# A change to a kernel

A Trainium2 kernel in raw Bass. Each change is traced through the code before it is run; then its result is given, and at the end why.

## The inputs

From the reference program:

~~~python
D_MODEL = 1024
BATCH = 1
SEQ = 256
DEPTH = 2
CTX_LEN = 256
GRID_W = 64
HEAD_DIM = 64
SSM_WIDTH = 512
SSM_GROUP = 16
SSM_GROUPS = SSM_WIDTH // SSM_GROUP
SSM_STATE = 64
DT_MIN = 0.001
DT_MAX = 0.1
GQA_HEADS = 8
GQA_KV_HEADS = 2
GQA_WIDTH = GQA_HEADS * HEAD_DIM
GQA_KV_WIDTH = GQA_KV_HEADS * HEAD_DIM
NA_HEADS = 8
NA_WIDTH = NA_HEADS * HEAD_DIM
NA_WIN_H = 8
NA_WIN_W = 16
Q_BLOCK = 128
ROPE_BASE = 10000.0
N_BRANCH = 3
IN_WIDTHS = (SSM_WIDTH, GQA_WIDTH, GQA_KV_WIDTH, GQA_KV_WIDTH, NA_WIDTH, NA_WIDTH, NA_WIDTH, N_BRANCH * D_MODEL)
IN_WIDTH = sum(IN_WIDTHS)
N_EXPERTS = 16
N_EXPERT_GROUPS = 4
EXPERTS_PER_GROUP = N_EXPERTS // N_EXPERT_GROUPS
TOP_K = 2
EXPERT_FF = 512
NORM_EPS = 1e-6
kernel_name = "hybrid_s5_gqa_natten_moe_dit"
~~~

The reference program's inputs, by name, type and shape:

~~~text
x: float32 [1, 256, 1024]
c: float32 [1, 1024]
ctx: float32 [1, 256, 1024]
c_ctx: float32 [1024]
w_mod: float32 [2, 1024, 6144]
b_mod: float32 [2, 6144]
norm1_g: float32 [2, 1024]
norm2_g: float32 [2, 1024]
w_in: float32 [2, 1024, 5888]
ssm_lam_re: float32 [2, 2, 32, 64]
ssm_lam_im: float32 [2, 2, 32, 64]
ssm_log_dt: float32 [2, 2, 32]
ssm_b_re: float32 [2, 2, 32, 64, 16]
ssm_b_im: float32 [2, 2, 32, 64, 16]
ssm_c_re: float32 [2, 2, 32, 16, 64]
ssm_c_im: float32 [2, 2, 32, 16, 64]
ssm_d: float32 [2, 512]
ssm_w_glu: float32 [2, 512, 512]
gqa_q_norm_g: float32 [2, 64]
gqa_k_norm_g: float32 [2, 64]
na_rpb: float32 [2, 8, 15, 31]
w_branch: float32 [2, 3, 512, 1024]
w_out: float32 [2, 1024, 1024]
router_w: float32 [1024, 16]
router_b: float32 [16]
moe_w_gate: float32 [2, 16, 1024, 512]
moe_w_up: float32 [2, 16, 1024, 512]
moe_w_down: float32 [2, 16, 512, 1024]
final_norm_g: float32 [1024]
~~~

## The kernel

This version passes the check below. Parts that the changes do not touch are left out, as marked.

~~~python
import math
from contextlib import ExitStack
import numpy as np
import concourse.bass as bass
from concourse import mybir
F32 = mybir.dt.float32
ALU = mybir.AluOpType
ACT = mybir.ActivationFunctionType
AX = mybir.AxisListType
P = 128
D = 1024
KD = D // P
CTX, LAT = 256, 256
NTOK = CTX + LAT
LAYERS = 2
GRID_W = 64
GRID_H = LAT // GRID_W
HD = 64
HEADS = 8
WID = 512
KW = WID // P
WIN_W = 16
RPB_ROWS, RPB_COLS = 15, 31
RPB_PAD = 2 * GRID_W - 1
NGRP, GRP, NST = 32, 16, 64
STEP = P // GRP
NCH = NTOK // STEP
NCC = CTX // STEP
GQ = 4
NQ = NGRP // GQ
NPOS = 2 * STEP + 1
NEXP, EGRP = 16, 4
KF = 4
EPS = 1e-6
FAR = 1e30
ROUND = 12582912.0
SLOT = 2048
RING = 6
S_MOD, S_U, S_QA, S_KV, S_QN, S_KN, S_VN, S_GLU, S_MIX, S_OUT, S_MOE = (
    0, 24, 26, 28, 29, 31, 33, 35, 36, 54, 58)
PER_LAYER = S_MOE + NEXP * RING
TURNS = NEXP // 2
BS = 64
def columns(*sizes):
    at, out = 0, {}
    for name, n in sizes:
        out[name] = slice(at, at + n)
        at += n
    return out, at
MISC, N_MISC = columns(("bmod", 48), ("n1", KD), ("n2", KD), ("qg", 1), ("kg", 1))
SSM, N_SSM = columns(("lre", NGRP), ("lim", NGRP), ("ldt", NGRP), ("bre", NGRP * GRP), ("bim", NGRP * GRP),
                     ("cre", NGRP * GRP), ("cim", NGRP * GRP))
CON, N_CON = columns(("ident", P), ("head_mean", P), ("model_mean", P), ("rot", P), ("cos", LAT), ("sin", LAT),
                     ("iota", NEXP), ("far_cols", GRID_W), ("rw", KD * NEXP), ("rb", NEXP), ("fg", KD),
                     ("c", 2 * KD))
LATE, N_LATE = columns(("before", P), ("slots", NTOK))
# ... lines 57 to 59 left out
PI_BELOW = 3.1415925
R_PICK, R_SLOT, R_SHARE = 0, 22, 23
BANKS = 4
def attention_units(layer):
    return [(br, i, half, q0, CTX if q0 < CTX else NTOK)
            for br in range(2) for i in range(KW) for half in range(2)
            for q0 in range(0 if layer == 0 else CTX, NTOK, P)]
def tile_jobs():
    names = []
    for l in range(LAYERS):
        names += [(l, "mod"), (l, "ms1")]
        names += [(l, "u", m) for m in range(KW)]
        for q in range(NQ):
# ... lines 73 to 88 left out
        names += [(l, "ms2"), (l, "rt")]
        names += [(l, "ht", t, n) for t in range(0 if l == 0 else CTX // P, NTOK // P) for n in range(2)]
        names += [(l, "rank")]
    names.append((LAYERS, "ms"))
    return {n: i for i, n in enumerate(names)}
JOB = tile_jobs()
class Link:
    def __init__(self, eng, sem):
        self.eng, self.sem, self.n = eng, sem, 0
    def __call__(self, ins, more=0):
        self.n += 1
        ins.then_inc(self.sem, 1)
        self.eng.wait_ge(self.sem, self.n + more)
def spread(ap, axis, n):
    v = ap.unsqueeze(axis)
    shape = list(v.shape)
    shape[axis] = n
    return v.broadcast_to(shape)
def backbone(nc, xT, wpack, misc, ssm, dskip, rpb, const, late, outT):
    ctx = ExitStack()
    with ctx:
        def sb(name, shape):
            return ctx.enter_context(nc.sbuf_tensor(name, shape, F32))
        def sem(name):
            return ctx.enter_context(nc.semaphore(name))
        def sems(name, n):
            return [sem(f"{name}{i}") for i in range(n)]
        u_dram = nc.dram_tensor("u_scratch", [WID, STEP, NCH], F32, kind="Internal").ap()
        y_dram = nc.dram_tensor("y_scratch", [WID, STEP, NCH], F32, kind="Internal").ap()
# ... lines 118 to 127 left out
        vn = sb("vn", [P, NTOK // P, WID])
        mod = sb("mod", [P, 6, KD, 2])
        amul = sb("amul", [P, 2, KD, 2])
        csil = sb("csil", [P, KD, 2])
# ... lines 132 to 137 left out
        tab = ctx.enter_context(nc.sbuf_tensor("tab", [P, 2 * NEXP + 1], mybir.dt.int32))
        ARENA = 20224
        arena = sb("arena", [P, ARENA])
        def cut(start, shape, parts=P):
            n = int(np.prod(shape))
            assert start + n <= ARENA, (start, shape)
            v = arena[0:parts, start:start + n]
            if len(shape) > 1:
                names = "abcd"[:len(shape)]
                v = v.rearrange(f"p ({' '.join(names)}) -> p {' '.join(names)}", **dict(zip(names, shape)))
            return v, start + n
# ... lines 149 to 164 left out
        ctmp, a2 = cut(a2, [GQ, NPOS, GRP])
        zs, a2 = cut(a2, [GQ, (NPOS - 2) * GRP], parts=GRP)
        tm, a2 = cut(a2, [2, GQ, P])
        dsk, a2 = cut(a2, [NGRP, GRP], parts=GRP)
        a3 = 0
        bo = [None] * 3
# ... lines 171 to 177 left out
        mg, _ = cut(a3, [KD, NTOK])
        sig, a6 = cut(a4, [2, NTOK])
        prod, a6 = cut(a6, [2, NTOK])
        lat_, _ = cut(a5 - 2 * KW * NTOK, [N_LATE])
        ht, a7 = cut(0, [NTOK // P, D])
        rt, a7 = cut(a7, [24, NTOK // P, NEXP])
        sel, a7 = cut(a7, [NTOK // P, BS])
        selw, a7 = cut(a7, [NTOK // P, BS])
        hs, a7 = cut(a7, [KD, BS])
        sg, a7 = cut(a7, [KF, BS])
        hid, a7 = cut(a7, [KF, BS])
        yT, a7 = cut(a7, [KD, BS])
        ys, a7 = cut(a7, [D], parts=BS)
        sw, a7 = cut(a7, [NTOK], parts=BS)
        assert a7 <= a5 - 2 * KW * NTOK
        twin = [v[:].rearrange("p k n -> p (k n)") for v in (qa, qn, kn, vn)]
        twin += [arena[:, ARENA - k * SLOT:ARENA - (k - 1) * SLOT] for k in (2, 1)]
        tile_ps = ctx.enter_context(nc.psum_tensor("tile_ps", [P, BANKS, 512], F32))
        turn_ps = ctx.enter_context(nc.psum_tensor("turn_ps", [P, 2, 512], F32))
        out_ps = ctx.enter_context(nc.psum_tensor("out_ps", [P, 2, 512], F32))
        const_in = sem("const_in")
        slot_in = sems("slot_in", RING)
        slot_used = sem("slot_used")
        tile_full, tile_free = sems("tile_full", BANKS), sems("tile_free", BANKS)
        turn_full, turn_free = sems("turn_full", 2), sems("turn_free", 2)
        out_full, out_free = sems("out_full", 2), sems("out_free", 2)
# ... lines 204 to 215 left out
        gelu_done, glu_done, mix_done = sem("gelu_done"), sem("glu_done"), sem("mix_done")
        rl_done, re_done, chosen, route_done, late_in = (
            sem("rl_done"), sem("re_done"), sem("chosen"), sem("route_done"), sem("late_in"))
        twin_in = sems("twin_in", RING)
        per_block = lambda name: [sem(f"{name}_{l}") for l in range(LAYERS)]
        eq_done, sel_done = per_block("eq_done"), per_block("sel_done")
        gather_full, hs_done = per_block("gather_full"), per_block("hs_done")
        gu_full, sg_done, hid_done = per_block("gu_full"), per_block("sg_done"), per_block("hid_done")
        down_full, yT_done = per_block("down_full"), per_block("yT_done")
        yt_full, ys_done = per_block("yt_full"), per_block("ys_done")
        w_full, sw_done = per_block("w_full"), per_block("sw_done")
        add_full = [sems(f"add_full{l}_", 2) for l in range(LAYERS)]
        add_done = [sems(f"add_done{l}_", 2) for l in range(LAYERS)]
        fin_done, stored = sem("fin_done"), sem("stored")
        def c(name):
            return con[:, CON[name]]
        def s_(name):
            return sm[:, SSM[name]]
        def bank(job):
            return tile_ps[:, JOB[job] % BANKS, :]
        def wait_full(eng, job, beyond=0):
            n = JOB[job]
            eng.wait_ge(tile_full[n % BANKS], n // BANKS + 1 + beyond)
        def wait_taken(eng, job, beyond=0):
            n = JOB[job]
            eng.wait_ge(tile_free[n % BANKS], n // BANKS + 1 + beyond)
        def wait_bank(pe, job, beyond=0):
            n = JOB[job]
            if n >= BANKS:
                pe.wait_ge(tile_free[n % BANKS], n // BANKS + beyond)
        def full(job, ins):
            ins.then_inc(tile_full[JOB[job] % BANKS], 1)
        def free(job, ins):
            ins.then_inc(tile_free[JOB[job] % BANKS], 1)
        def static_loads(p):
            return (S_MOE - 1 - p) // RING + 1
        def loads_before(l, p):
            return l * (static_loads(p) + TURNS)
        def before(eng, e):
            return eng.value_load(tab[0:1, e:e + 1] if isinstance(e, int) else tab[0:1, bass.ds(e, 1)],
                                  min_val=0, max_val=NEXP + 2 * NTOK // BS)
        def each_block(eng, i, odd, body):
            base = before(eng, i * 2 + odd)
            count = eng.value_load(tab[0:1, bass.ds(i * 2 + (odd + NEXP + 1), 1)], min_val=1, max_val=NTOK // BS)
            with eng.Fori(0, count) as b:
                body(b, base + b)
        def wait_added(eng, l):
            total = before(eng, NEXP)
            for o in range(2):
                eng.wait_ge(add_done[l][o], total * 4 + 5)
        const_dram = const
        units = [attention_units(l) for l in range(LAYERS)]
        n_before = [0, len(units[0])]
        n_lat = [sum(u[0] == 1 and u[3] >= CTX for u in us) for us in units]
        LOADS = 4
        block = ctx.enter_context(nc.Block())
        @block.sync
        def _(sp):
            sp.dma_start(con[:], const_dram).then_inc(const_in, 16)
            sp.dma_start(mis[:], misc.rearrange("l p n -> p l n")).then_inc(const_in, 16)
            sp.dma_start(x[:], xT.rearrange("(k p) n -> p k n", p=P)).then_inc(const_in, 16)
            def load(dst, arrived, n):
                src = wpack[n] if isinstance(n, int) else wpack[bass.ds(n, 1)].rearrange("a p n -> (a p) n")
                sp.dma_start(dst, src).then_inc(arrived, 16)
            for l in range(LAYERS):
                first = l * PER_LAYER
                if l:
                    sp.wait_ge(down_full[l - 1], before(sp, NEXP - 1))
                for n in range(RING):
                    load(ring[:, n, :], slot_in[n], first + n)
                with sp.Fori(1, S_MOE // RING) as i:
                    for n in range(RING):
                        sp.wait_ge(slot_used, (i - 1) * RING + (l * S_MOE + n + 1))
                        load(ring[:, n, :], slot_in[n], i * RING + (first + n))
                for n in range(S_MOE // RING * RING, S_MOE):
                    sp.wait_ge(slot_used, l * S_MOE + n - RING + 1)
                    load(ring[:, n % RING, :], slot_in[n % RING], first + n)
                for n in range(RING):
                    held = (S_MOE - 1 - n) // RING * RING + n
                    sp.wait_ge(slot_used, l * S_MOE + held + 1)
                    load(ring[:, n, :], slot_in[n], first + S_MOE + n)
                for o in range(2):
                    sp.wait_ge(out_free[o], (l + 1) * KW)
                sp.wait_ge(glu_done, (l + 1) * KW)
                for n in range(RING):
                    load(twin[n], twin_in[n], first + S_MOE + RING + n)
                sp.wait_ge(route_done, l + 1)
                with sp.Fori(1, TURNS) as i:
                    for odd in range(2):
                        sp.wait_ge(down_full[l], before(sp, i * 2 + (odd - 1)))
                        for n in range(RING):
                            load(twin[n] if odd else ring[:, n, :], (twin_in if odd else slot_in)[n],
                                 i * (2 * RING) + (first + S_MOE + odd * RING + n))
            for m in range(KD):
                sp.wait_ge(fin_done, m + 1)
                sp.dma_start(outT[m * P:(m + 1) * P, :], h[:, m, CTX:]).then_inc(stored, 16)
            sp.wait_ge(stored, 16 * KD)
        @block.tensor
        def _(pe):
            def mm(out, lhsT, rhs, start=True, stop=True):
                return nc.tensor.matmul(out, lhsT, rhs, start=start, stop=stop)
            def slot(l, n, parts=KD):
                pe.wait_ge(slot_in[n % RING], 16 * (loads_before(l, n % RING) + n // RING + 1))
                return ring[:, n % RING, :].rearrange("p (k n) -> p k n", k=parts)
            def product(job, terms, out=None, release=0, begin=True, end=True):
                if begin:
                    wait_bank(pe, job)
                out = bank(job) if out is None else out
                for k, (lhsT, rhs) in enumerate(terms):
                    ins = mm(out, lhsT, rhs, k == 0, k == len(terms) - 1)
                    if k == 0 and release:
                        ins.then_inc(slot_used, release)
                if end:
                    full(job, ins)
            def mean_square(job, nn, c0, release=0):
                wait_bank(pe, job)
                for k in range(KD):
                    pe.wait_ge(sq_done, nn * KD + k + 1)
                    ins = mm(bank(job)[:, c0:], c("model_mean"), h[:, k, c0:], k == 0, k == KD - 1)
                    if k == 0 and release:
                        ins.then_inc(slot_used, release)
                full(job, ins)
            def project(job, w, m, src, c0, release=0):
                product(job, [(w[:, k, m * P:(m + 1) * P], src[:, k, c0:]) for k in range(w.shape[1])],
                        bank(job)[:, c0:], release)
            for l in range(LAYERS):
                c0 = 0 if l == 0 else CTX
                if l == 0:
                    pe.wait_ge(const_in, 48)
                    pe.wait_ge(csil_done, 1)
                job = (l, "mod")
                for n in range(24):
                    w = slot(l, S_MOD + n)
# ... lines 349 to 356 left out
                for q in range(NQ):
                    pe.wait_ge(wm_done, l * NQ + q + 1)
                    for r in range(2):
                        job = (l, "wt", q, r)
                        wait_bank(pe, job)
                        for g in range(GQ):
                            ins = nc.tensor.transpose(bank(job)[:, g * P:(g + 1) * P],
                                                      wm[:, r, g].rearrange("p j h -> p (j h)"), c("ident"))
                        full(job, ins)
                    job = (l, "st", q)
# ... lines 367 to 370 left out
                    for g in range(GQ):
                        for r in range(2):
                            ins = mm(bank(job)[:, (2 * g + r) * NCH:(2 * g + r + 1) * NCH], wt[:, r, g, :],
                                     ug[:, q * GQ + g, :])
                    full(job, ins)
# ... lines 376 to 401 left out
                for q in range(NQ + 1):
# ... lines 403 to 412 left out
                    if q:
# ... lines 414 to 417 left out
                        for g in range(GQ):
                            G = o * GQ + g
# ... lines 420 to 430 left out
                for n in range(len(us) + 3):
# ... lines 432 to 437 left out
                    if 2 <= n < len(us) + 2:
# ... lines 439 to 442 left out
                        for t in range(nk // P):
                            ins = nc.tensor.transpose(turn_ps[:, N % 2, t * P:(t + 1) * P],
                                                      probs[:, N % 3, t * P:(t + 1) * P], c("ident"))
                        ins.then_inc(turn_full[N % 2], 1)
                    if n >= 3:
                        N, (br, i, half, q0, nk) = n_before[l] + n - 3, us[n - 3]
                        O = (l * 2 + br) * KW + i
# ... lines 450 to 453 left out
                        for t in range(nk // P):
                            v = va[:, t, a:a + HD] if br == 0 else vn[:, t, i * P + a:i * P + a + HD]
                            ins = mm(out_ps[a:a + HD, O % 2, q0:q0 + P], v, pt[:, N % 2, t, :],
                                     t == 0, t == nk // P - 1)
                        if (half, q0) == (1, NTOK - P):
# ... lines 459 to 483 left out
                job = (l, "rt")
                tiles = range(c0 // P, NTOK // P)
                for t in tiles:
                    product(job, [(h[:, k, t * P:(t + 1) * P], c("rw")[:, k * NEXP:(k + 1) * NEXP]) for k in range(KD)],
                            bank(job)[:, t * NEXP:(t + 1) * NEXP], 0, t == tiles[0], t == tiles[-1])
                for t in tiles:
                    for n in range(2):
                        job = (l, "ht", t, n)
                        wait_bank(pe, job)
                        for k in range(4):
                            ins = nc.tensor.transpose(bank(job)[:, k * P:(k + 1) * P],
                                                      h[:, 4 * n + k, t * P:(t + 1) * P], c("ident"))
                        full(job, ins)
                pe.wait_ge(chosen, l + 1)
                pe.wait_ge(late_in, 16 * (l + 1))
                pick = rt[:, R_PICK]
                job = (l, "rank")
                for t in tiles:
                    product(job, [(c("model_mean"), pick[:, s]) for s in tiles if s < t] +
                            [(lat_[:, LATE["before"]], pick[:, t])],
                            bank(job)[:, t * NEXP:(t + 1) * NEXP], 0, t == tiles[0], False)
                product(job, [(c("model_mean"), pick[:, t]) for t in tiles], bank(job)[:, 64:64 + NEXP], 0, False)
                for j in [(l, "rank")] + [(l, "ht", t, n) for t in tiles for n in range(2)]:
                    wait_taken(pe, j)
                pe.wait_ge(route_done, l + 1)
                G, GU, DN, W = (tile_ps[:, k, :] for k in range(4))
                def turn_outputs(r):
                    pe.wait_ge(yT_done[l], r + 1)
                    pe.wait_ge(route_done, l + 1)
                    for m in range(KD):
                        ins = nc.tensor.transpose(turn_ps[0:BS, m // 4, (m % 4) * P:(m % 4 + 1) * P], yT[:, m, :],
                                                  c("ident"))
                    ins.then_inc(yt_full[l], 1)
                def add_outputs(r):
                    pe.wait_ge(ys_done[l], r + 1)
                    pe.wait_ge(sw_done[l], r + 1)
                    for m in range(KD):
                        pe.wait_ge(add_done[l][m % 2], r * 4 + (m // 2 + 1))
                        mm(out_ps[:, m % 2, c0:], ys[:, m * P:(m + 1) * P], sw[:, c0:])\
                            .then_inc(add_full[l][m % 2], 1)
                def block_products(w, b, r):
                    pe.wait_ge(sel_done[l], r + 1)
                    for k in range(KD):
                        for t in tiles:
                            ins = mm(G[:, k * BS:(k + 1) * BS], ht[:, t, k * P:(k + 1) * P], sel[:, t],
                                     t == tiles[0], t == tiles[-1])
                    ins.then_inc(gather_full[l], 1)
                    turn_outputs(r)
                    pe.wait_ge(hs_done[l], r + 1)
                    for f in range(2 * KF):
                        wf = w[2 * (f % KF // 2) + f // KF].rearrange("p (k n) -> p k n", k=KD)
                        for k in range(KD):
                            ins = mm(GU[:, f * BS:(f + 1) * BS], wf[:, k, (f % 2) * P:(f % 2 + 1) * P], hs[:, k],
                                     k == 0, k == KD - 1)
                    ins.then_inc(gu_full[l], 1)
                    add_outputs(r)
                    for t in tiles:
                        ins = nc.tensor.transpose(W[0:BS, t * P:(t + 1) * P], selw[:, t], c("ident"))
                    ins.then_inc(w_full[l], 1)
                    pe.wait_ge(hid_done[l], r + 1)
                    for m in range(KD):
                        wd = w[4 + m // 4].rearrange("p (k n) -> p k n", k=KF)
                        for k in range(KF):
                            ins = mm(DN[:, m * BS:(m + 1) * BS], wd[:, k, (m % 4) * P:(m % 4 + 1) * P], hid[:, k],
                                     k == 0, k == KF - 1)
                    ins.then_inc(down_full[l], 1)
                with pe.Fori(0, TURNS) as i:
                    for odd in range(2):
                        for n in range(RING):
                            if odd:
                                pe.wait_ge(twin_in[n], i * 16 + 16 * (l * TURNS + 1))
                            else:
                                pe.wait_ge(slot_in[n], i * 16 + 16 * (loads_before(l, n) + static_loads(n) + 1))
                        w = twin if odd else [ring[:, n, :] for n in range(RING)]
                        each_block(pe, i, odd, lambda b, r: block_products(w, b, r))
                total = before(pe, NEXP)
                turn_outputs(total)
                add_outputs(total)
                for o in range(2):
                    pe.wait_ge(add_done[l][o], total * 4 + 5)
            mean_square((LAYERS, "ms"), 2 * LAYERS, CTX)
        @block.scalar
        def _(act):
            A = nc.scalar.activation
            link = Link(act, act_link)
            def copy(job, out, src):
                wait_full(act, job)
                free(job, nc.scalar.copy(out, src))
            def squares(nn, c0, ready):
                for k in range(KD):
                    ready(k)
                    A(h[:, k, c0:], x[:, k, c0:], ACT.Square).then_inc(sq_done, 1)
            def root(nn, job, c0):
                wait_taken(act, job)
                A(rstd[:, c0:], rstd[:, c0:], ACT.Sqrt).then_inc(root_done, 1)
            def modulate(nn, which, c0):
                for k in range(KD):
                    act.wait_ge(hx_done, nn * KD + k + 1)
                    for s in range(c0 // CTX, 2):
                        ins = A(h[:, k, s * CTX:(s + 1) * CTX], h[:, k, s * CTX:(s + 1) * CTX], ACT.Identity,
                                scale=amul[:, which, k, s:s + 1], bias=mod[:, 3 * which, k, s:s + 1])
                    ins.then_inc(h_done, 1)
            act.wait_ge(const_in, 48)
            A(csil[:].rearrange("p a b -> p (a b)"), c("c"), ACT.Silu).then_inc(csil_done, 1)
            for l in range(LAYERS):
                c0 = 0 if l == 0 else CTX
# ... lines 590 to 611 left out
                for q in range(NQ):
                    for r in range(2):
                        job = (l, "wt", q, r)
                        wait_full(act, job)
                        if q:
                            wait_full(act, (l, "st", q - 1))
                        free(job, nc.scalar.copy(wt[:, r].rearrange("p g n -> p (g n)"), bank(job)))
                for m in range(KW):
                    copy((l, "qa", m), qa[:, m, c0:], bank((l, "qa", m))[:, c0:])
                copy((l, "ka"), ka[:], bank((l, "ka")))
                copy((l, "va"), va[:].rearrange("p t n -> p (t n)"), bank((l, "va")))
                for m in range(KW):
                    job = (l, "qn", m)
                    wait_full(act, job)
                    free(job, nc.scalar.mul(qn[:, m, c0:], bank(job)[:, c0:], HD ** -0.5))
                for m in range(KW):
                    copy((l, "kn", m), kn[:, m, :], bank((l, "kn", m)))
                for t in range(NTOK // P):
                    copy((l, "vn", t), vn[:, t, :], bank((l, "vn", t)))
# ... lines 631 to 642 left out
                for q in range(NQ):
                    if q:
                        act.wait_ge(tm_in, 16 * STEP * (l * NQ + q))
                    for n in range(2):
                        job = (l, "z", q, n)
                        copy(job, zs[:, 2 * n:2 * n + 2].rearrange("p g n -> p (g n)"), bank(job)[0:GRP, 0:480])
                    act.wait_ge(zd_done, l * NQ + q + 1)
                    if q >= 2:
# ... lines 651 to 654 left out
                    if q:
                        copy((l, "y", q - 1), ug[:, (q - 1) * GQ:q * GQ].rearrange("p g c -> p (g c)"),
                             bank((l, "y", q - 1))[:, 0:GQ * NCH])
                copy((l, "y", NQ - 1), ug[:, (NQ - 1) * GQ:].rearrange("p g c -> p (g c)"),
                     bank((l, "y", NQ - 1))[:, 0:GQ * NCH])
                for q in range(NQ):
# ... lines 661 to 666 left out
                for r in range(GRID_H):
                    for rk in range(GRID_H):
                        row = l * HEADS * RPB_ROWS + RPB_ROWS // 2 + rk - r
                        act.dma_start(
                            bias[(r % 2) * GRID_W:(r % 2 + 1) * GRID_W, r // 2, :, rk],
                            bass.AP(tensor=rpb.tensor, offset=row * GRID_W * RPB_PAD + GRID_W - 1,
                                    ap=[[RPB_PAD - 1, GRID_W], [RPB_ROWS * GRID_W * RPB_PAD, HEADS], [1, GRID_W]]))\
                            .then_inc(bias_in, 16)
                us = units[l]
                for n in range(len(us) + 4):
# ... lines 677 to 684 left out
                    if n >= 4 and us[n - 4][2:4] == (1, NTOK - P):
                        br, i = us[n - 4][0:2]
                        O = (l * 2 + br) * KW + i
                        act.wait_ge(out_full[O % 2], O // 2 + 1)
                        nc.scalar.copy(bo[1 + br][:, i, c0:], out_ps[:, O % 2, c0:]).then_inc(out_free[O % 2], 1)
                act.wait_ge(y_in, 16 * (l + 1))
                for t in range(KW):
# ... lines 692 to 708 left out
                    wait_full(act, job)
                    free(job, A(sig[:, n % 2, c0:], bank(job)[:, c0:], ACT.Sigmoid))
                squares(2 * l + 1, c0, lambda k: wait_taken(act, (l, "wo", k)))
                root(2 * l + 1, (l, "ms2"), c0)
                modulate(2 * l + 1, 1, c0)
                act.wait_ge(rl_done, l + 1)
                A(rt[:, 3, c0 // P:], rt[:, 2, c0 // P:], ACT.Exp).then_inc(re_done, 1)
                for t in range(c0 // P, NTOK // P):
                    for n in range(2):
                        copy((l, "ht", t, n), ht[:, t, n * 512:(n + 1) * 512], bank((l, "ht", t, n)))
                def copy_outputs(r):
                    act.wait_ge(yt_full[l], r + 1)
                    nc.scalar.copy(ys.rearrange("p (a n) -> p a n", a=2), turn_ps[0:BS]).then_inc(ys_done[l], 1)
                def block_copies(b, r):
                    act.wait_ge(gather_full[l], r + 1)
                    nc.scalar.copy(hs.rearrange("p k n -> p (k n)"), tile_ps[:, 0, :]).then_inc(hs_done[l], 1)
                    copy_outputs(r)
                    act.wait_ge(gu_full[l], r + 1)
                    A(sg.rearrange("p k n -> p (k n)"), tile_ps[:, 1, 0:KF * BS], ACT.Silu).then_inc(sg_done[l], 1)
                    act.wait_ge(w_full[l], r + 2)
                    nc.scalar.copy(sw[:, c0:], tile_ps[0:BS, 3, c0:]).then_inc(sw_done[l], 1)
                    act.wait_ge(down_full[l], r + 1)
                    nc.scalar.copy(yT.rearrange("p k n -> p (k n)"), tile_ps[:, 2, :]).then_inc(yT_done[l], 1)
                act.wait_ge(route_done, l + 1)
                with act.Fori(0, TURNS) as i:
                    for odd in range(2):
                        each_block(act, i, odd, block_copies)
                copy_outputs(before(act, NEXP))
            wait_added(act, LAYERS - 1)
            squares(2 * LAYERS, CTX, lambda k: None)
            root(2 * LAYERS, (LAYERS, "ms"), CTX)
        def into_steps(dve, link, l, q):
            job = (l, "st", q)
            gs = slice(q * GQ, (q + 1) * GQ)
            v = bank(job).rearrange("p (g r c) -> p r g c", r=2, c=NCH)
            wait_full(dve, job)
            dve.tensor_copy(st[0:NST, :, gs, 1:], v[0:NST])
            dve.tensor_copy(st[NST:P, :, gs, 1:NCC + 1][:, :, :, ::-1], v[NST:P, :, :, 0:NCC])
            free(job, dve.tensor_copy(st[NST:P, :, gs, NCC + 1:][:, :, :, ::-1], v[NST:P, :, :, NCC:]))
        @block.vector
        def _(dve):
            link = Link(dve, dve_link)
            TT, TS, STT, CP = dve.tensor_tensor, dve.tensor_scalar, dve.scalar_tensor_tensor, dve.tensor_copy
            def discretise(l):
# ... lines 753 to 760 left out
                for part in (TWO_PI_1, TWO_PI_2, TWO_PI_3):
                    link(STT(th, n, -part, th, ALU.mult, ALU.add))
                TS(th, th, PI_BELOW, -PI_BELOW, ALU.min, ALU.max).then_inc(trig_in, 1)
                link(dve.memset(pw[:, 0, 0], 1.0))
# ... lines 765 to 807 left out
                F, B = slice(0, NST), slice(NST, P)
# ... lines 809 to 819 left out
            def rms(nn, job, c0):
                wait_full(dve, job)
                free(job, TS(rstd[:, c0:], bank(job)[:, c0:], EPS, None, ALU.add))
                dve.wait_ge(root_done, nn + 1)
                link(dve.reciprocal(rstd[:, c0:], rstd[:, c0:]))
            def normalise(nn, c0):
                for k in range(KD):
                    TT(h[:, k, c0:], x[:, k, c0:], rstd[:, c0:], ALU.mult).then_inc(hx_done, 1)
            def route(l, c0):
                t0 = c0 // P
                T = NTOK // P - t0
                R = lambda k, n=NEXP: rt[:, k, t0:, 0:n]
                col = lambda k: rt[:, k, t0:, 0:1]
                def wide(v, n):
                    return v.broadcast_to([P, T, n])
                def first_max(out, src, n, m, tmp):
                    link(dve.tensor_reduce(col(m), src, AX.X, ALU.max))
                    link(TT(R(tmp, n), src, wide(col(m), n), ALU.is_equal))
                    iota = spread(c("iota")[:, 0:n], 1, T)
                    link(STT(R(tmp, n), R(tmp, n), -64.0, iota, ALU.mult, ALU.add))
                    link(dve.tensor_reduce(col(m), R(tmp, n), AX.X, ALU.min))
                    link(TT(out, R(tmp, n), wide(col(m), n), ALU.is_equal))
# ... lines 842 to 854 left out
                Q = lambda k: R(k, EGRP)
# ... lines 856 to 871 left out
                first_max(R(21), R(20), NEXP, 17, 18)
                link(STT(R(20), R(21), -3 * FAR, R(20), ALU.mult, ALU.add))
                first_max(R(22), R(20), NEXP, 17, 18)
                TT(R(R_PICK), R(21), R(22), ALU.add).then_inc(chosen, 1)
# ... lines 876 to 884 left out
                n_blk, total = rt[:, 1, 0, :], rt[:, 2, 0, :]
                link(TS(n_blk, bank(job)[:, 64:64 + NEXP], D / BS, (BS - 1) / (2 * BS), ALU.mult, ALU.add))
                free(job, TS(n_blk, n_blk, ROUND, None, ALU.add))
                wait_taken(dve, job)
                link(TS(n_blk, n_blk, ROUND, 1.0, ALU.subtract, ALU.max))
                link(TT(R(R_SLOT), R(R_SLOT), R(R_PICK), ALU.mult))
                link(TS(R(R_SLOT), R(R_SLOT), 1000.0, None, ALU.subtract))
                ones = rt[:, 3, 0, :]
                link(dve.memset(ones, 1.0))
                link(dve.tensor_tensor_scan(total, ones, n_blk, 0.0, ALU.mult, ALU.add))
                link(dve.memset(tab[:, 0:1], 0))
                link(CP(tab[:, 1:NEXP + 1], total))
                link(CP(tab[:, NEXP + 1:], n_blk))
                dve.memset(yT, 0.0).then_inc(yT_done[l], 1)
                dve.memset(sw, 0.0).then_inc(sw_done[l], 1)
                dve.memset(sel[:, 0], 0.0).then_inc(w_full[l], 1)
                dve.memset(sel[:, 1], 0.0).then_inc(add_done[l][0], 1)
                dve.memset(sel[:, 2], 0.0).then_inc(add_done[l][1], 1)
                dve.memset(sel[:, 3], 0.0).then_inc(route_done, 1)
                dve.wait_ge(route_done, l + 1)
            dve.wait_ge(const_in, 48)
            for l in range(LAYERS):
                c0 = 0 if l == 0 else CTX
                segs = range(c0 // CTX, 2)
                ms = lambda k: mis[:, l, MISC[k]]
                discretise(l)
                job = (l, "mod")
                wait_full(dve, job)
                free(job, TT(mod[:].rearrange("p a k s -> p (a k) s"), bank(job)[:, 0:96].rearrange("p (a s) -> p a s", s=2),
                             spread(ms("bmod"), 2, 2), ALU.add))
                wait_taken(dve, job)
                link(STT(amul[:, 0], mod[:, 1], 1.0, spread(ms("n1"), 2, 2), ALU.add, ALU.mult))
                link(STT(amul[:, 1], mod[:, 4], 1.0, spread(ms("n2"), 2, 2), ALU.add, ALU.mult))
                TS(qg8[:], ms("qg"), HD ** -0.5, None, ALU.mult).then_inc(mod_done, 1)
                dve.wait_ge(mod_done, l + 1)
# ... lines 920 to 954 left out
                for m in range(KW + 1):
# ... lines 956 to 962 left out
                    link(dve.reciprocal(qrs[:, t:], qrs[:, t:]))
                    STT(v[:, t:], v[:, t:], g, qrs[:, t:], ALU.mult, ALU.mult).then_inc(qnorm_done, 1)
                    dve.wait_ge(qnorm_done, n)
                    job = (l, "rope", m)
# ... lines 967 to 977 left out
                for n in range(len(us) + 3):
                    if n < len(us):
# ... lines 980 to 987 left out
                        N = n_before[l] + n
                        dve.tensor_reduce(smx[:, 0, N % 64:N % 64 + 1], bank(job)[:, 0:nk], AX.X, ALU.max,
                                          negate=True).then_inc(max_done, 1)
                    if 1 <= n <= len(us):
                        N = n_before[l] + n - 1
                        wait_taken(dve, (l, "sc", n - 1))
                        dve.reciprocal(smx[:, 2, N % 64:N % 64 + 1], smx[:, 1, N % 64:N % 64 + 1]).then_inc(inv_done, 1)
                    if n >= 3:
                        N, nk = n_before[l] + n - 3, us[n - 3][4]
                        dve.wait_ge(turn_full[N % 2], N // 2 + 1)
                        CP(pt[:, N % 2, 0:nk // P].rearrange("p t n -> p (t n)"), turn_ps[:, N % 2, 0:nk])\
                            .then_inc(turn_free[N % 2], 1)
                dve.wait_ge(gelu_done, (l + 1) * KW)
# ... lines 1001 to 1023 left out
                for m in range(KD):
                    job = (l, "wo", m)
                    wait_full(dve, job)
                    for s in segs:
                        t = slice(s * CTX, (s + 1) * CTX)
                        ins = STT(x[:, m, t], bank(job)[:, t], mod[:, 2, m, s:s + 1], x[:, m, t], ALU.mult, ALU.add)
                    free(job, ins)
                for m in range(KD):
                    wait_taken(dve, (l, "wo", m))
                rms(2 * l + 1, (l, "ms2"), c0)
                normalise(2 * l + 1, c0)
                route(l, c0)
                T = (NTOK - c0) // P
                S = lambda v: v[:, c0 // P:]
                def add_outputs(r):
                    for m in range(KD):
                        dve.wait_ge(add_full[l][m % 2], r * 4 + (m // 2 + 1))
                        for s in segs:
                            t = slice(s * CTX, (s + 1) * CTX)
                            ins = STT(x[:, m, t], out_ps[:, m % 2, t], mod[:, 5, m, s:s + 1], x[:, m, t],
                                      ALU.mult, ALU.add)
                        ins.then_inc(add_done[l][m % 2], 1)
                def block_steps(e, b, r):
                    one = lambda k: rt[:, k, c0 // P:, bass.ds(e, 1)].broadcast_to([P, T, BS])
                    slots = spread(lat_[:, bass.ds(b * BS + LATE["slots"].start, BS)], 1, T)
                    dve.wait_ge(w_full[l], r + 1)
                    TT(S(sel), slots, one(R_SLOT), ALU.is_equal).then_inc(eq_done[l], 1)
                    dve.wait_ge(eq_done[l], r + 1)
                    TT(S(selw), S(sel), one(R_SHARE), ALU.mult).then_inc(sel_done[l], 1)
                    dve.wait_ge(sg_done[l], r + 1)
                    TT(hid.rearrange("p k n -> p (k n)"), tile_ps[:, 1, KF * BS:2 * KF * BS],
                       sg.rearrange("p k n -> p (k n)"), ALU.mult).then_inc(hid_done[l], 1)
                    add_outputs(r)
                with dve.Fori(0, TURNS) as i:
                    for odd in range(2):
                        e = i * 2 + odd
                        each_block(dve, i, odd, lambda b, r: block_steps(e, b, r))
                add_outputs(before(dve, NEXP))
                wait_added(dve, l)
            rms(2 * LAYERS, (LAYERS, "ms"), CTX)
            for k in range(KD):
                STT(h[:, k, CTX:], x[:, k, CTX:], c("fg")[:, k:k + 1], rstd[:, CTX:], ALU.mult, ALU.mult)\
                    .then_inc(fin_done, 1)
        @block.gpsimd
        def _(pool):
            link = Link(pool, pool_link)
            TT = pool.tensor_tensor
# ... lines 1071 to 1101 left out
def constants(c, c_ctx, router_w, router_b, final_norm_g):
    out = np.zeros((P, N_CON), np.float32)
    out[:, CON["ident"]] = np.eye(P)
    out[:, CON["head_mean"]] = np.kron(np.eye(P // HD), np.full((HD, HD), 1 / HD))
    out[:, CON["model_mean"]] = 1 / D
# ... lines 1107 to 1116 left out
    by_channel = np.tile(np.repeat(ang[:, :, None, :], 2, 2).transpose(0, 2, 3, 1).reshape(HD, LAT), (2, 1))
# ... lines 1118 to 1129 left out
    def by_col(w):
        n = w.shape[1] // 256
        return w.reshape(KD, P, n, 256).transpose(2, 1, 0, 3).reshape(n, P, SLOT)
    def by_half(w):
        n = w.shape[1] // 512
        return w.reshape(KW, P, n, 512).transpose(2, 1, 0, 3).reshape(n, P, SLOT)
# ... lines 1136 to 1152 left out
def kernel(x, c, ctx, c_ctx, w_mod, b_mod, norm1_g, norm2_g, w_in,
# ... lines 1154 to 1163 left out
    tiles = lambda v: np.asarray(v).reshape(LAYERS, -1, P).transpose(0, 2, 1)
    twice = lambda v: np.tile(np.asarray(v), (1, P // HD))[:, :, None]
# ... lines 1166 to 1188 left out
    for name, a in lay.items():
        arrays[f"in_{name}"] = np.ascontiguousarray(a)
        args.append(nc.dram_tensor(f"in_{name}", a.shape, F32, kind="ExternalInput").ap())
    args.append(nc.dram_tensor("outT", (D, LAT), F32, kind="ExternalOutput").ap())
# ... lines 1193 to 1196 left out
~~~

## The check

Each version is built for the chip and then run in the instruction-level simulator with its race detector on. The run must end, and the outputs must be finite and agree with the reference within bounds. A version can fail by a data race, a semaphore race, a deadlock, NaN or inf, wrong values, a read of memory that it has not written, or a refusal by the build. The simulator fills memory that was never written with NaN and refuses most reads of bytes that still belong to an earlier tile.

## Change 1, to the kernel above

~~~diff
--- before.py
+++ after.py
@@ -40,7 +40,7 @@
     0, 24, 26, 28, 29, 31, 33, 35, 36, 54, 58)
 PER_LAYER = S_MOE + NEXP * RING
 TURNS = NEXP // 2
-BS = 64
+BS = 128
 def columns(*sizes):
     at, out = 0, {}
     for name, n in sizes:
@@ -187,8 +187,8 @@
         sg, a7 = cut(a7, [KF, BS])
         hid, a7 = cut(a7, [KF, BS])
         yT, a7 = cut(a7, [KD, BS])
-        ys, a7 = cut(a7, [D], parts=BS)
-        sw, a7 = cut(a7, [NTOK], parts=BS)
+        ys, a7 = cut(a7, [D])
+        sw, a7 = cut(a7, [NTOK])
         assert a7 <= a5 - 2 * KW * NTOK
         twin = [v[:].rearrange("p k n -> p (k n)") for v in (qa, qn, kn, vn)]
         twin += [arena[:, ARENA - k * SLOT:ARENA - (k - 1) * SLOT] for k in (2, 1)]
@@ -280,7 +280,7 @@
             for l in range(LAYERS):
                 first = l * PER_LAYER
                 if l:
-                    sp.wait_ge(down_full[l - 1], before(sp, NEXP - 1))
+                    sp.wait_ge(down_full[l - 1], before(sp, NEXP - 1) * 2)
                 for n in range(RING):
                     load(ring[:, n, :], slot_in[n], first + n)
                 with sp.Fori(1, S_MOE // RING) as i:
@@ -302,7 +302,7 @@
                 sp.wait_ge(route_done, l + 1)
                 with sp.Fori(1, TURNS) as i:
                     for odd in range(2):
-                        sp.wait_ge(down_full[l], before(sp, i * 2 + (odd - 1)))
+                        sp.wait_ge(down_full[l], before(sp, i * 2 + (odd - 1)) * 2)
                         for n in range(RING):
                             load(twin[n] if odd else ring[:, n, :], (twin_in if odd else slot_in)[n],
                                  i * (2 * RING) + (first + S_MOE + odd * RING + n))
@@ -506,47 +506,50 @@
                 for j in [(l, "rank")] + [(l, "ht", t, n) for t in tiles for n in range(2)]:
                     wait_taken(pe, j)
                 pe.wait_ge(route_done, l + 1)
-                G, GU, DN, W = (tile_ps[:, k, :] for k in range(4))
                 def turn_outputs(r):
-                    pe.wait_ge(yT_done[l], r + 1)
-                    pe.wait_ge(route_done, l + 1)
+                    for o in range(2):
+                        pe.wait_ge(add_done[l][o], r * 4 + 1)
+                    pe.wait_ge(yT_done[l], r * 2 + 2)
                     for m in range(KD):
-                        ins = nc.tensor.transpose(turn_ps[0:BS, m // 4, (m % 4) * P:(m % 4 + 1) * P], yT[:, m, :],
+                        ins = nc.tensor.transpose(turn_ps[:, m // 4, (m % 4) * P:(m % 4 + 1) * P], yT[:, m, :],
                                                   c("ident"))
                     ins.then_inc(yt_full[l], 1)
                 def add_outputs(r):
                     pe.wait_ge(ys_done[l], r + 1)
-                    pe.wait_ge(sw_done[l], r + 1)
                     for m in range(KD):
                         pe.wait_ge(add_done[l][m % 2], r * 4 + (m // 2 + 1))
-                        mm(out_ps[:, m % 2, c0:], ys[:, m * P:(m + 1) * P], sw[:, c0:])\
+                        mm(turn_ps[:, m % 2, c0:], ys[:, m * P:(m + 1) * P], sw[:, c0:])\
                             .then_inc(add_full[l][m % 2], 1)
                 def block_products(w, b, r):
+                    pe.wait_ge(sw_done[l], r + 1)
                     pe.wait_ge(sel_done[l], r + 1)
                     for k in range(KD):
                         for t in tiles:
-                            ins = mm(G[:, k * BS:(k + 1) * BS], ht[:, t, k * P:(k + 1) * P], sel[:, t],
-                                     t == tiles[0], t == tiles[-1])
-                    ins.then_inc(gather_full[l], 1)
+                            ins = mm(tile_ps[:, k // 4, (k % 4) * BS:(k % 4 + 1) * BS],
+                                     ht[:, t, k * P:(k + 1) * P], sel[:, t], t == tiles[0], t == tiles[-1])
+                        if k % 4 == 3:
+                            ins.then_inc(gather_full[l], 1)
                     turn_outputs(r)
-                    pe.wait_ge(hs_done[l], r + 1)
+                    pe.wait_ge(hs_done[l], r * 2 + 2)
                     for f in range(2 * KF):
                         wf = w[2 * (f % KF // 2) + f // KF].rearrange("p (k n) -> p k n", k=KD)
                         for k in range(KD):
-                            ins = mm(GU[:, f * BS:(f + 1) * BS], wf[:, k, (f % 2) * P:(f % 2 + 1) * P], hs[:, k],
-                                     k == 0, k == KD - 1)
-                    ins.then_inc(gu_full[l], 1)
+                            ins = mm(tile_ps[:, 2 + f // KF, (f % KF) * BS:(f % KF + 1) * BS],
+                                     wf[:, k, (f % 2) * P:(f % 2 + 1) * P], hs[:, k], k == 0, k == KD - 1)
+                        if f % KF == KF - 1:
+                            ins.then_inc(gu_full[l], 1)
                     add_outputs(r)
                     for t in tiles:
-                        ins = nc.tensor.transpose(W[0:BS, t * P:(t + 1) * P], selw[:, t], c("ident"))
+                        ins = nc.tensor.transpose(tile_ps[:, 0, t * P:(t + 1) * P], selw[:, t], c("ident"))
                     ins.then_inc(w_full[l], 1)
                     pe.wait_ge(hid_done[l], r + 1)
                     for m in range(KD):
                         wd = w[4 + m // 4].rearrange("p (k n) -> p k n", k=KF)
                         for k in range(KF):
-                            ins = mm(DN[:, m * BS:(m + 1) * BS], wd[:, k, (m % 4) * P:(m % 4 + 1) * P], hid[:, k],
-                                     k == 0, k == KF - 1)
-                    ins.then_inc(down_full[l], 1)
+                            ins = mm(out_ps[:, m // 4, (m % 4) * BS:(m % 4 + 1) * BS],
+                                     wd[:, k, (m % 4) * P:(m % 4 + 1) * P], hid[:, k], k == 0, k == KF - 1)
+                        if m % 4 == 3:
+                            ins.then_inc(down_full[l], 1)
                 with pe.Fori(0, TURNS) as i:
                     for odd in range(2):
                         for n in range(RING):
@@ -718,17 +721,21 @@
                         copy((l, "ht", t, n), ht[:, t, n * 512:(n + 1) * 512], bank((l, "ht", t, n)))
                 def copy_outputs(r):
                     act.wait_ge(yt_full[l], r + 1)
-                    nc.scalar.copy(ys.rearrange("p (a n) -> p a n", a=2), turn_ps[0:BS]).then_inc(ys_done[l], 1)
+                    nc.scalar.copy(ys.rearrange("p (a n) -> p a n", a=2), turn_ps[:]).then_inc(ys_done[l], 1)
                 def block_copies(b, r):
-                    act.wait_ge(gather_full[l], r + 1)
-                    nc.scalar.copy(hs.rearrange("p k n -> p (k n)"), tile_ps[:, 0, :]).then_inc(hs_done[l], 1)
+                    for n in range(2):
+                        act.wait_ge(gather_full[l], r * 2 + (n + 1))
+                        nc.scalar.copy(hs[:, 4 * n:4 * n + 4].rearrange("p k n -> p (k n)"), tile_ps[:, n, :])\
+                            .then_inc(hs_done[l], 1)
                     copy_outputs(r)
-                    act.wait_ge(gu_full[l], r + 1)
-                    A(sg.rearrange("p k n -> p (k n)"), tile_ps[:, 1, 0:KF * BS], ACT.Silu).then_inc(sg_done[l], 1)
+                    act.wait_ge(gu_full[l], r * 2 + 1)
+                    A(sg.rearrange("p k n -> p (k n)"), tile_ps[:, 2, :], ACT.Silu).then_inc(sg_done[l], 1)
                     act.wait_ge(w_full[l], r + 2)
-                    nc.scalar.copy(sw[:, c0:], tile_ps[0:BS, 3, c0:]).then_inc(sw_done[l], 1)
-                    act.wait_ge(down_full[l], r + 1)
-                    nc.scalar.copy(yT.rearrange("p k n -> p (k n)"), tile_ps[:, 2, :]).then_inc(yT_done[l], 1)
+                    nc.scalar.copy(sw[:, c0:], tile_ps[:, 0, c0:]).then_inc(sw_done[l], 1)
+                    for n in range(2):
+                        act.wait_ge(down_full[l], r * 2 + (n + 1))
+                        nc.scalar.copy(yT[:, 4 * n:4 * n + 4].rearrange("p k n -> p (k n)"), out_ps[:, n, :])\
+                            .then_inc(yT_done[l], 1)
                 act.wait_ge(route_done, l + 1)
                 with act.Fori(0, TURNS) as i:
                     for odd in range(2):
@@ -895,7 +902,8 @@
                 link(dve.memset(tab[:, 0:1], 0))
                 link(CP(tab[:, 1:NEXP + 1], total))
                 link(CP(tab[:, NEXP + 1:], n_blk))
-                dve.memset(yT, 0.0).then_inc(yT_done[l], 1)
+                for n in range(2):
+                    dve.memset(yT[:, 4 * n:4 * n + 4], 0.0).then_inc(yT_done[l], 1)
                 dve.memset(sw, 0.0).then_inc(sw_done[l], 1)
                 dve.memset(sel[:, 0], 0.0).then_inc(w_full[l], 1)
                 dve.memset(sel[:, 1], 0.0).then_inc(add_done[l][0], 1)
@@ -1040,7 +1048,7 @@
                         dve.wait_ge(add_full[l][m % 2], r * 4 + (m // 2 + 1))
                         for s in segs:
                             t = slice(s * CTX, (s + 1) * CTX)
-                            ins = STT(x[:, m, t], out_ps[:, m % 2, t], mod[:, 5, m, s:s + 1], x[:, m, t],
+                            ins = STT(x[:, m, t], turn_ps[:, m % 2, t], mod[:, 5, m, s:s + 1], x[:, m, t],
                                       ALU.mult, ALU.add)
                         ins.then_inc(add_done[l][m % 2], 1)
                 def block_steps(e, b, r):
@@ -1051,7 +1059,8 @@
                     dve.wait_ge(eq_done[l], r + 1)
                     TT(S(selw), S(sel), one(R_SHARE), ALU.mult).then_inc(sel_done[l], 1)
                     dve.wait_ge(sg_done[l], r + 1)
-                    TT(hid.rearrange("p k n -> p (k n)"), tile_ps[:, 1, KF * BS:2 * KF * BS],
+                    dve.wait_ge(gu_full[l], r * 2 + 2)
+                    TT(hid.rearrange("p k n -> p (k n)"), tile_ps[:, 3, :],
                        sg.rearrange("p k n -> p (k n)"), ALU.mult).then_inc(hid_done[l], 1)
                     add_outputs(r)
                 with dve.Fori(0, TURNS) as i:
~~~

### Trace

1. Hunks in order.
 - `BS` goes 64 to 128. It feeds `sel`, `selw`, `hs`, `sg`, `hid`, `yT`, the slot window, `n_blk` and the `value_load` bounds.
 - `ys` and `sw` are cut on all 128 partitions.
 - Both SP waits on `down_full` take doubled values.
 - PE: gather goes to `tile_ps` banks 0 and 1, gate to bank 2, up to bank 3, the `selw` transposes to bank 0, down to `out_ps`, and the adds to `turn_ps`. `gather_full`, `gu_full` and `down_full` rise by 2 per block. The `sw_done` wait moves to the block start, and `turn_outputs` swaps its `route_done` wait for `add_done`.
 - ACT: `hs` and `yT` are copied in halves, `sg` from bank 2, `sw` from bank 0.
 - DVE: two `yT` memsets, adds read `turn_ps`, `hid` reads bank 3 with a new `gu_full` wait.

2. Space, in floats: `ht` 4096, `rt` 1536 (5632), `sel` 6144, `selw` 6656, `hs` 7680, `sg` 8192, `hid` 8704, `yT` 9728, `ys` 10752, `sw` 11264; it was 9216. The assert needs `a5` of at least 15360, and the lines setting `a5` are left out. The arena is 20224 with the last two twin slots from 16128, so 11264 does not reach those. The assert itself cannot be settled here. The growth may lie over `mg`, `sig` or `prod`. Those feed the "wo" products, which DVE has taken before `route` writes there.

3. Counts. `n_blk` is count/128 + 127/256, rounded to nearest: count 1 gives 0.504, so 1; 128 gives 1.496, so 1; 129 gives 1.504, so 2; 0 gives 0, raised to 1 by max. The block total is at most 16 + 1024/128 = 24, equal to `NEXP+2*NTOK//BS`. One expert has at most 512/128 = 4 blocks, equal to `NTOK//BS`. Block 3 reads slots 384 to 511, inside the 512 columns. Bounds hold.

4. Shapes. Gather output is `(k % 4) * BS` wide 128, four per bank, 512 fp32. Each gate or up half is 4*128 = 512, one bank. The transpose of `selw[:, t]`, 128 by 128, fills all partitions of bank 0. The add contracts `ys` and `sw` over 128 partitions and writes at most 512 columns. `hid` has one PSUM input (bank 3) and one SBUF input, which the Trainium skill allows VectorE. Accumulation groups in a bank run one after another, each finished before the next `start`, so the cleared written-bits hurt no open group.

5. Initial values: `yT_done` 2, `sw_done` 1, `w_full` 1, `add_done` 1 each, all from DVE before `route_done`. At r=0 PE needs `sw_done` 1, `add_done` 1 and `yT_done` 2: met. At r=5 it needs 6, 21 and 12: `sw_done` 1+5, `add_done` 1+20, `yT_done` 2+10, exactly five completed blocks.

6. Could gather overwrite bank 0 while ACT still copies `sw`? `pe.wait_ge(sw_done[l], r + 1)` precedes it. Bank 1's last reader is the second `hs` half of block r-1, covered by that block's `hs_done` wait of 2(r-1)+2. ACT's first half reads bank 0 at `gather_full` 2r+1 while PE writes bank 1: different banks. The `selw` transposes reuse bank 0 only after `hs_done` 2r+2.

7. Banks 2 and 3 on the next trip: DVE's `hid` waits for `sg_done` and finishes with `hid_done`, which PE waits on before the down products of that block. So both reads are over before the next gate product. ACT reads bank 2 at `gu_full` 2r+1 while PE fills bank 3, and DVE reads bank 3 only at 2r+2.

8. `turn_ps` now has two users. Transposes of block r write both banks after `add_done` reaches 4r+1 for both parities, so all adds of r-1 have been read. Then ACT copies both banks, and PE's adds wait `ys_done` r+1 before overwriting. m=0 waits 4r+1, m=2 waits 4r+2, m=6 waits 4r+4; DVE's `add_full` waits are the matching 4r + m//2 + 1. The dropped `route_done` wait is redundant: PE waits for it before the loop.

9. `out_ps`: ACT copies bank n at `down_full` 2r+1+n while PE may be writing the other bank. The next down product follows `turn_outputs(r+1)`, whose `yT_done` wait is 2(r+1)+2. `yT` is rewritten only after a down product, which follows on PE the transposes reading it; the Trainium skill states that matmuls complete in program order.

10. SBUF reuse: does the first `hs` half of r+1 trample the up products of r? It needs a `gather_full` from matmuls later on PE, so those are done. `sg` is rewritten after `gu_full` of r+1, after PE saw `hid_done` of r. `hid` is rewritten after `sg_done` of r+1, behind the down products of r. `sel` is rewritten at `w_full` r+1, behind both gather and transposes of r-1. `ys` is rewritten at `yt_full` r+1, behind the adds of r-1. `sw` is rewritten at `w_full` r+2, behind the adds of r.

11. The epilogue calls `add_outputs(total)` without a `sw_done` wait of its own. Who orders the last `sw` copy? `turn_outputs(total)` waits `yT_done` 2*total+2, raised by ACT copies queued after the `sw` copy, and then `add_outputs(total)` waits `ys_done` total+1, raised later still. The Trainium skill gives ScalarE a strict FIFO queue. It does not spell out that a later completion implies an earlier one there. In the printed code, though, `modulate` puts `h_done` only on the second of two ACT writes, and PE reads both in layer 0, so the check already accepts that ordering. The same path covers bank 0 before layer 1 writes it.

12. Cycle test. PE gate and up need `hs`, which needs only gather. PE adds need `ys`, which ACT copies before `sg`, and DVE's adds, which follow `hid`. `hid` needs `sg` and `gu_full`, both raised without further PE progress. ACT's `sw` copy needs the transposes, which follow the adds but precede PE's `hid_done` wait. Nothing closes a ring.

13. SP: previous use of a weight buffer ends with expert 2i+odd-2, so `before(2i+odd-1)` blocks times 2 increments is the exact finish. The second increment is at m=7, after the last read of `w[5]`. For layer 1, `before(NEXP - 1) * 2` covers expert 14, the last ring user; ring slots are then free.

14. Layer change: PE ends on `add_done` total*4+5, hence `turn_ps` is free; `out_ps` is free by the last `yT_done`. The `w_full`, `yT_done` and other semaphores are one per layer, so no stale values carry over. The Pool lines are left out, so their early layer 1 writes cannot be followed.

15. Weighing: every new bank handoff and count closes. The riskiest new access is the epilogue's read of `sw` without its own wait, closed by `pe.wait_ge(yT_done[l], r * 2 + 2)` and ACT's order. The unseen `a5` remains a small build risk. A pass is expected.

Verdict before the run: it passes the check (chance of passing: 88 in 100).

### Result

The version passed the check.

## Why change 1 passed

A near version failed with a data race:

~~~text
PsumBankConflict: PSUM bank conflict (core 0): PE WRITE(turn_ps) and the earlier DVE READ(turn_ps) both use PSUM bank 4, partitions 0-31, and nothing orders them: the earlier instruction is DVE instruction #1148 and engine PE is only synchronized with DVE instructions through #1146.
[cut]
~~~

From that version to this one:

~~~diff
--- before.py
+++ after.py
@@ -508,4 +508,6 @@
                 pe.wait_ge(route_done, l + 1)
                 def turn_outputs(r):
+                    for o in range(2):
+                        pe.wait_ge(add_done[l][o], r * 4 + 1)
                     pe.wait_ge(yT_done[l], r * 2 + 2)
                     for m in range(KD):
~~~

Change 1 moves the add products from `out_ps` to `turn_ps`, which `turn_outputs` already fills with transposes, so the bank gets a new reader: DVE's `STT(x[:, m, t], turn_ps[:, m % 2, t], ...)`. Before `turn_outputs(r)` writes, the reads for all four `m` of each parity from the previous call must be over. `pe.wait_ge(add_done[l][o], r * 4 + 1)` demands exactly that: one initial increment plus 4 per earlier call.

The other wait there, `yT_done`, comes from ACT after the two opening memsets and does not cover DVE's adds of m=6 and m=7 of the previous call. Inside a block, `pe.wait_ge(sel_done[l], r + 1)` also stands behind them, since DVE issues the next `sel` after `add_outputs`. The closing `turn_outputs(total)` has no such wait.

The near version lacks the two `add_done` lines. Its message names PE's write and DVE's read of `turn_ps`, bank 4, with PE synchronized only through #1146 while the read is #1148. Likely this is the closing call: PE's own waits in `add_outputs` at m=6 and m=7 reach only the reads of m=4 and m=5, leaving m=6, in bank 0 of `turn_ps`, unordered. The message does not name the call. The rule, that two engines' accesses to one bank and 32-partition quadrant must be ordered, is in both the message and the Trainium skill's PSUM page.

The trace in hindsight. Step 8 decided the case: it named the two users of `turn_ps` and closed them with `add_done` at 4r+1. It did not note that `sel_done` backs this up inside a block, so the closing call is where the added wait is indispensable. Step 15 picked the closing read of `sw` as riskiest; the near run points to `turn_ps` instead. Step 2 left `a5` open and step 14 left the Pool lines open; the pass settles for the build and the simulator that the assert holds and that no Pool conflict was found. Step 11's ordering through later ACT increments leaned partly on PE waits for `h_done` in left-out lines. The simulator accepted it; that settles nothing about the chip.

To carry over. When a change makes two producers share a PSUM bank, check that each write waits for the other use's last reader, and test the call after the loop separately, where waits from the loop body are absent.
